# A change to a kernel

A Trainium2 kernel in raw Bass. Each change is traced through the code before it is run; then its result is given, and at the end why.

## The inputs

From the reference program:

~~~python
D_MODEL = 1024
BATCH = 1
SEQ = 2048
DEPTH = 1
CHUNK = 64
N_META = 16
HEAD_DIM = 64
A_HEADS = 8
A_KV_HEADS = 2
A_WINDOW = 128
A_WINDOW_CHUNKS = A_WINDOW // CHUNK
B_HEADS = 8
B_KV_RANK = 128
IDX_HEADS = 8
IDX_DIM = 64
TOPK_MAX = 256
B_Q_BLOCK = 64
D_FF = -(-8 * D_MODEL // (3 * 256)) * 256
DEEPNORM_ALPHA = (2 * DEPTH) ** 0.25
DEEPNORM_BETA = (8 * DEPTH) ** -0.25
A_Q = A_HEADS * HEAD_DIM
A_KV = A_KV_HEADS * HEAD_DIM
B_Q = B_HEADS * HEAD_DIM
IN_COLS = (A_Q, A_KV, A_KV, B_Q, B_KV_RANK, IDX_HEADS * IDX_DIM, IDX_DIM, IDX_HEADS, 2 * D_MODEL)
IN_WIDTH = sum(IN_COLS)
kernel_name = "hybrid_swa_sink_dsa_gated_deepnorm"
_drawn_inputs = setup_inputs
def setup_inputs(seed: int = 0) -> dict:
    key = jax.random.key(seed)
    ks = jax.random.split(key, 24)
    def nrm(k, shape, scale):
        return jax.random.normal(k, shape, jnp.float32) * scale
    beta = DEEPNORM_BETA
    return {
        "x": nrm(ks[0], (BATCH, SEQ, D_MODEL), 1.0),
        "meta_tokens": nrm(ks[1], (N_META, D_MODEL), 1.0),
        "ln0_g": 1.0 + nrm(ks[2], (D_MODEL,), 0.02),
        "ln0_b": nrm(ks[3], (D_MODEL,), 0.02),
        "w_in": nrm(ks[4], (DEPTH, D_MODEL, IN_WIDTH), D_MODEL ** -0.5),
        "b_gate": nrm(ks[5], (DEPTH, 2 * D_MODEL), 0.02),
        "kv_norm_g": 1.0 + nrm(ks[6], (DEPTH, B_KV_RANK), 0.02),
        "w_uk": nrm(ks[7], (DEPTH, B_HEADS, B_KV_RANK, HEAD_DIM), B_KV_RANK ** -0.5),
        "w_uv": nrm(ks[8], (DEPTH, B_HEADS, B_KV_RANK, HEAD_DIM), B_KV_RANK ** -0.5),
        "k_idx_g": 1.0 + nrm(ks[9], (DEPTH, IDX_DIM), 0.02),
        "k_idx_b": nrm(ks[10], (DEPTH, IDX_DIM), 0.02),
        "sinks": nrm(ks[11], (DEPTH, A_HEADS), 0.5),
        "w_o_a": nrm(ks[12], (DEPTH, A_Q, D_MODEL), A_Q ** -0.5 * beta),
        "w_o_b": nrm(ks[13], (DEPTH, B_Q, D_MODEL), B_Q ** -0.5 * beta),
        "w_out": nrm(ks[14], (DEPTH, D_MODEL, D_MODEL), D_MODEL ** -0.5 * beta),
        "ln1_g": 1.0 + nrm(ks[15], (DEPTH, D_MODEL), 0.02),
        "ln1_b": nrm(ks[16], (DEPTH, D_MODEL), 0.02),
        "w_ff_gate": nrm(ks[17], (DEPTH, D_MODEL, D_FF), D_MODEL ** -0.5),
        "w_ff_up": nrm(ks[18], (DEPTH, D_MODEL, D_FF), D_MODEL ** -0.5),
        "w_ff_down": nrm(ks[19], (DEPTH, D_FF, D_MODEL), D_FF ** -0.5 * beta),
        "ln2_g": 1.0 + nrm(ks[20], (DEPTH, D_MODEL), 0.02),
        "ln2_b": nrm(ks[21], (DEPTH, D_MODEL), 0.02),
    }
def setup_inputs(seed=0):
    import zlib
    import numpy as np
    out = dict(_drawn_inputs(seed))
    spreads = {}
    factors = {'meta_tokens': 8.0,
     'b_gate': 8.0,
     'kv_norm_g': 8.0,
     'k_idx_g': 5.134,
     'k_idx_b': 6.364,
     'sinks': 8.0,
     'ln1_g': 2.748,
     'ln1_b': 2.729,
     'ln2_g': 2.953,
     'ln2_b': 2.749}
    for name, (base, spread) in spreads.items():
        noise = np.random.default_rng([zlib.crc32(name.encode()), seed]).standard_normal(out[name].shape)
        drawn = base * np.exp(spread * noise) if base else spread * noise
        out[name] = __import__('jax').numpy.asarray(drawn.astype(out[name].dtype))
    for name, factor in factors.items():
        out[name] = (out[name] * factor).astype(out[name].dtype)
    return out
~~~

## The kernel

This version passes the check below. Parts that the changes do not touch are left out, as marked.

~~~python
from contextlib import ExitStack
import concourse.bass as bass
from concourse import mybir
ALU = mybir.AluOpType
ACT = mybir.ActivationFunctionType
AX = mybir.AxisListType.X
F32 = mybir.dt.float32
F32R = mybir.dt.float32r
I32 = mybir.dt.int32
BF16 = mybir.dt.bfloat16
P = 128
D = 1024
KT = D // P
SEQ = 2048
META = 16
# ... lines 16 to 22 left out
GROUP = 512
NG = SEQ // GROUP
TPG = GROUP // P
ALPHA = 2.0 ** 0.25
PAD = CHUNK
LP = L + PAD
BIG = 1e37
START = 1
# ... lines 31 to 34 left out
FIRST_CHUNKS, KEY_CHUNKS = [4, 5, 10, 15, 11, 12, 13, 14], 4
# ... lines 36 to 53 left out
CELL, NPASS, RING, LEAD, NORM_AT = 4 * GROUP, 2, 4, 3, [2, 4, 6, 8]
def f32(ap):
    return ap.bitcast(F32)
class Scope(ExitStack):
# ... lines 58 to 60 left out
    def sb(self, name, shape, dt=F32):
        return self.enter_context(self.nc.sbuf_tensor(f"{self.tag}_{name}", shape, dt))
    def ps(self, name, shape):
        return self.enter_context(self.nc.psum_tensor(f"{self.tag}_{name}", shape, F32))
    def sem(self, name):
        self.all_sems.append(self.enter_context(self.nc.semaphore(f"{self.tag}_{name}")))
        return self.all_sems[-1]
    def begin(self, sp):
        for sem in self.all_sems:
            sp.sem_inc(sem, START)
    def sems(self, name, n=2):
        return [self.sem(f"{name}{i}") for i in range(n)]
# ... lines 73 to 115 left out
UNITS, LOADS = unit_order()
# ... lines 117 to 125 left out
def project_and_select(nc, x, meta_tokens, ln0_g, ln0_b, w_in, b_gate, kv_norm_g, k_idx_g, k_idx_b, h0, proj, v_nat, h_kept, c_kept, dist_kept, late_score, w_uk, wuk_t):
    c_nat_kept, c_hi_kept, c_lo_kept = c_kept
    with Scope(nc, "pj") as s:
        h_hi, h_lo = [s.sb(f"h_hi{u}", [P, KT, GROUP], F32R) for u in range(2)], [s.sb(f"h_lo{u}", [P, KT, GROUP], F32R) for u in range(2)]
        ident = s.sb("ident", [P, P])
        raw = [s.sb(f"raw{u}", [P, KT, P]) for u in range(2)]
# ... lines 132 to 134 left out
        of_units = (s.sems("w_loaded"), s.sem("hi_ready"), s.sem("lo_ready"), s.sem("acc_ready"), s.sem("acc_copied"), s.sems("stored", 3), s.sems("h_loaded"),
                    s.sem("g_loaded"), s.sem("key_loaded"), s.sem("nat_ready"), s.sem("square_ready"), s.sem("var_ready"), s.sem("rstd_ready"),
                    s.sem("norm_ready"), s.sem("back_ready"), s.sem("key_hi"), s.sem("key_lo"), s.sem("v_stored"), s.sems("n_stored"), s.sems("c_stored"))
# ... lines 138 to 143 left out
        with Scope(nc, "ln") as a:
# ... lines 145 to 162 left out
            x_loaded, w_loaded = a.sems("x_loaded"), a.sems("w_loaded", len(FIRST_CHUNKS))
            var_ready, rstd_ready, centered, scaled, h_ready = a.sem("var_ready"), a.sem("rstd_ready"), a.sem("centered"), a.sem("scaled"), a.sem("h_ready")
            h_stored = a.sems("h_stored", 3)
            turned_ready, hi_ready, lo_ready = a.sem("turned_ready"), a.sem("hi_ready"), a.sem("lo_ready")
# ... lines 167 to 185 left out
            with nc.Block() as block:
# ... lines 187 to 269 left out
                def _(dve):
# ... lines 271 to 288 left out
                    def low_part(i):
                        n = TOKENS[i][1]
                        dve.wait_ge(hi_ready, i + 1 + START)
                        dve.tensor_tensor(split_of(h_lo, hm_lo, i), turned[i % 2][:, :, 0:n], f32(split_of(h_hi, hm_hi, i)), ALU.subtract).then_inc(lo_ready, 1)
# ... lines 293 to 329 left out
                def _(act):
# ... lines 331 to 338 left out
                    def high_part(i):
                        n, g = TOKENS[i][1], i // TPG
                        act.wait_ge(turned_ready, i + 1 + START)
                        if g in (2, 3):
                            act.wait_ge(acc_ready, NF * (g - 1) + START)
                            act.wait_ge(kept_stored[g - 2], 32 + START)
                        act.activation(split_of(h_hi, hm_hi, i), turned[i % 2][:, :, 0:n], ACT.Copy).then_inc(hi_ready, 1)
# ... lines 346 to 370 left out
        with Scope(nc, "se") as a:
            w_hi, w_lo = [first_hi, a.sb("w_hi", [P, KT, P], F32R)], [first_lo, a.sb("w_lo", [P, KT, P], F32R)]
# ... lines 373 to 438 left out
            with nc.Block() as block:
                @block.sync
                def _(sp):
# ... lines 442 to 462 left out
                    def load_qi(t):
                        sp.wait_ge(qi_lo, t + START)
                        cols = slice(t * P + PAD + META, t * P + PAD + META + P)
# ... lines 466 to 468 left out
                    def store_row(u):
                        chunk, g, k = UNITS[u]
# ... lines 471 to 491 left out
                    for n in range(FIRST_STEP, LAST_STEP + 1):
                        m = n + IDX_AHEAD
                        for u in units_in(n):
                            chunk, g, k = UNITS[u]
# ... lines 496 to 521 left out
                def _(pool):
# ... lines 523 to 527 left out
                    def low_part(k, quarters=range(4)):
                        for e in quarters:
                            if e == 0:
                                pool.wait_ge(hi_ready, k + 1 + START)
                            of = slice(2 * e, 2 * e + 2)
                            last = pool.tensor_tensor(w_lo[k % 2][:, of, :], raw[k % 2][:, of, :], f32(w_hi[k % 2][:, of, :]), ALU.subtract)
                            if e == 3:
                                last.then_inc(lo_ready, 1)
# ... lines 536 to 660 left out
                def _(pe):
# ... lines 662 to 677 left out
                    def piece(u, c):
                        chunk, g, k = UNITS[u]
# ... lines 680 to 693 left out
                    def index(m, b):
# ... lines 695 to 702 left out
                        for a in range(0, wb, 512):
                            n = min(512, wb - a)
                            cols = slice(a0 + a, a0 + a + n)
# ... lines 706 to 729 left out
                def _(act):
                    def high_part(k):
                        if k == 1:
                            act.wait_ge(first_loaded[1], 16 + START)
                        else:
                            act.wait_ge(w_loaded[k % 2], 16 * (k // 2) + START)
                            act.wait_ge(acc_ready, LAST_OF_LOAD[k - 2] + 1 + START)
                        act.activation(w_hi[k % 2][:, :, :], raw[k % 2][:, :, :], ACT.Copy).then_inc(hi_ready, 1)
                    def evacuate(u):
                        chunk, g, k = UNITS[u]
# ... lines 740 to 1025 left out
def attention(nc, proj, v_nat, wuk_t, w_uv, sinks, attn, c_kept, dist_kept, score, done_with):
    c_nat_kept, c_hi_kept, c_lo_kept = c_kept
    with Scope(nc, "at") as s:
# ... lines 1029 to 1067 left out
        id_ready, const_ready, w_loaded, c_loaded = s.sem("id_ready"), s.sem("const_ready"), s.sem("w_loaded"), s.sems("c_loaded")
# ... lines 1069 to 1134 left out
        with nc.Block() as block:
            @block.sync
            def _(sp):
# ... lines 1138 to 1140 left out
                cols = slice(PAD + META, PAD + META + P)
# ... lines 1142 to 1159 left out
                def load_qb(t):
                    sp.wait_ge(misc_ready, misc_at["absorbed", t - 1, 1] + 1 + START)
                    cols = slice(t * P + PAD + META, t * P + PAD + META + P)
                    sp.dma_start(qb[:, :, :], proj[R_QB:R_QB + 512, cols].rearrange("(j p) c -> p j c", p=P)).then_inc(qb_loaded, 16)
                def load_window(t):
                    sp.wait_ge(stats_a, t + START)
                    cols = slice(t * P + PAD + META, t * P + PAD + META + P)
# ... lines 1167 to 1342 left out
            def _(pe):
# ... lines 1344 to 1351 left out
                def logits(n, b):
# ... lines 1353 to 1361 left out
                    for a in range(0, wb, 512):
                        m = min(512, wb - a)
                        cols = slice(a0 + a, a0 + a + m)
# ... lines 1365 to 1587 left out
            def _(dve):
                def latent(n, b):
# ... lines 1590 to 1603 left out
                    if b + 1 == len(blocks(t)):
                        dve.drain()
                        dve.sem_inc(u_ready, 1)
                def low_absorbed(t, n):
                    dve.wait_ge(ql_hi_ready, 2 * t + n + 1 + START)
                    dve.tensor_tensor(of_parity(ql_lo[t % 2], n), misc[:, :].rearrange("p (j q) -> p j q", j=4),
                                      f32(of_parity(ql_hi[t % 2], n)), ALU.subtract).then_inc(misc_free, 1)
                def window(t, n):
# ... lines 1612 to 1621 left out
                    dve.tensor_tensor(u_a[:, 4 * n:4 * n + 4, :].rearrange("p (j e) c -> p e j c", e=2),
                                      big_l[i % 2][:, :].rearrange("p (e j c) -> p e j c", e=2, j=2)[:, :, :, 0:WA],
                                      dist_a[:, :].rearrange("p (a b c) -> p a b c", a=1, b=1).to_broadcast([P, 2, 2, WA]),
                                      ALU.subtract).then_inc(log_free, 1)
# ... lines 1626 to 1683 left out
                def distances(t):
# ... lines 1685 to 1687 left out
                    dve.scalar_tensor_tensor(out=d[:, w - P:w], in0=query_key[:, w - P:w], scalar=float(-P * t), in1=d[:, w - P:w],
                                             op0=ALU.subtract, op1=ALU.max, reverse0=True)
# ... lines 1690 to 1732 left out
                dve.wait_ge(w_loaded, 16 * 5 + START)
# ... lines 1734 to 1741 left out
                dve.sem_inc(const_ready, 1)
# ... lines 1743 to 1761 left out
def mix_and_ffn(nc, proj, attn, h0, h1_turned_d, h1_nat, comb, f_kept, down_comb, w_o_a, w_o_b, w_out, ln1_g, ln1_b, w_gate, w_up, w_down,
                ln2_g, ln2_b, out, outer):
    with Scope(nc, "ff") as s:
# ... lines 1765 to 1778 stand in the diff
            gates_all, turned_all = r.sb("gates", [P, 4, GROUP]), r.sb("turned", [P, 4, GROUP])
        f_q = [s.sb(f"f_q{u}", [P, FT // 2, GROUP]) for u in range(5)]
        rest = s.sb("rest", [P, 2 * len(PRODUCTS) * CELL - 5 * FT // 2 * GROUP])
        raw_all = s.sb("raw", [P, 3 * KT * 2 * P])
# ... lines 1783 to 1789 left out
        w_hi, w_lo = [[w_all[:, e, u * D:u * D + D] for u in range(2)] for e in range(2)]
        gates = [gates_all[:, 2 * u:2 * u + 2, :] for u in range(2)]
        fstage = resid_all[:, 2:4, :].rearrange("p a (b c) -> p (a b) c", c=GROUP)
        fsums = resid_all[:, 4:7, :].rearrange("p a (b c) -> p (a b) c", c=GROUP)
# ... lines 1794 to 1807 stand in the diff
        mix_ready, mix_hi_ready, mix_lo_ready = s.sem("mix_ready"), s.sem("mix_hi_ready"), s.sem("mix_lo_ready")
        pair_free = s.sems("pair_free", TPG)
        sums_ready = s.sem("sums_ready")
        var_ready, rstd_ready = s.sem("var_ready"), s.sem("rstd_ready")
        h1_ready, h1_turned, h1_stored, nat_stored = s.sem("h1_ready"), s.sem("h1_turned"), s.sem("h1_stored"), s.sem("nat_stored")
        job_loaded, job_done, job_stored = s.sems("job_loaded"), s.sem("job_done"), s.sems("job_stored")
        h_loaded, h_hi_ready, h_lo_ready = s.sems("h_loaded"), s.sem("h_hi_ready"), s.sem("h_lo_ready")
        raw_loaded, sum_ready, f_hi_ready, f_lo_ready = s.sems("raw_loaded", 3), s.sems("sum_ready"), s.sem("f_hi_ready"), s.sem("f_lo_ready")
        product_ready, snapped, corner_ready, silu_ready, feat_ready = (s.sem("product_ready"), s.sem("snapped"), s.sem("corner_ready"),
                                                                        s.sem("silu_ready"), s.sem("feat_ready"))
        feat_stored = s.sems("feat_stored", 3)
        fsum_ready, fsum_stored = s.sem("fsum_ready"), s.sems("fsum_stored", 4)
        fq_loaded, b_loaded, resid_loaded = s.sems("fq_loaded", 5), s.sems("b_loaded", RING), s.sems("resid_loaded")
# ... lines 1821 to 1832 stand in the diff
        order = []
        for g in range(NG):
# ... lines 1835 to 1849 left out
        Z, X, W = 0, 2, 4
# ... lines 1851 to 1868 left out
        def h_source(p, q, e):
            ks = slice(2 * e, 2 * e + 2)
            late = slice(4 + 2 * e, 6 + 2 * e)
            return {"A11": h1_turned_d[2 * p][:, ks, :], "A12": h1_turned_d[2 * p][:, late, :], "S2": comb[p, 3][:, ks, :], "S1": comb[p, 0][:, ks, :],
                    "S3": comb[p, 2][:, ks, :], "A22": comb[p, 1][:, ks, :], "S4": h1_turned_d[2 * p + 1][:, late, :]}[PRODUCTS[q]]
        def b_source(q, k):
            even, odd = w_down[2 * k * P:2 * k * P + P, :], w_down[2 * k * P + P:2 * k * P + 2 * P, :]
            return {"A11": even[:, 0:GROUP], "A12": odd[:, 0:GROUP], "S2": down_comb[3][:, k, :], "S1": down_comb[0][:, k, :], "S3": down_comb[2][:, k, :],
                    "S4": odd[:, GROUP:D], "A22": down_comb[1][:, k, :]}[DOWN[q]]
# ... lines 1878 to 1881 left out
        with nc.Block() as block:
            @block.sync
# ... lines 1884 to 1906 stand in the diff
                            sp.wait_ge(job_stored[u], 16 * len(range(u, many, 2)) + START)
                def load_job(i):
                    kind, p, k = JOBS[i]
# ... lines 1910 to 1916 stand in the diff
                        sp.wait_ge(h1_stored, NG * 32 * TPG + START)
                    for u in range(2):
                        if kind == "h":
                            src = h1_turned_d[2 * p + u].rearrange("p (b k) c -> p b k c", b=2)[:, :, k, :]
                        else:
                            src = w_down[2 * k * P:2 * k * P + 2 * P, u * GROUP:u * GROUP + GROUP].rearrange("(b p) c -> p b c", p=P)
                        sp.dma_start(dst[:, 2 * u:2 * u + 2, :], src).then_inc(job_loaded[i % 2], 16)
                def store_job(i):
                    kind, p, k = JOBS[i]
                    src = job_m[i % 2] if i < TPG else job_f
                    to = comb[p] if kind == "h" else down_comb
                    sp.wait_ge(job_done, i + 1 + START)
                    sp.dma_start(to[:, :, k, :].rearrange("t p c -> p t c"), src).then_inc(job_stored[i % 2], 16)
                def load_h(piece):
                    p, q, e = piece // (2 * NQ), piece // 2 % NQ, piece % 2
                    if piece >= 2:
                        sp.wait_ge(h_lo_ready, piece - 1 + START)
# ... lines 1934 to 1939 stand in the diff
                    sp.dma_start(hstage[e], h_source(p, q, e)).then_inc(h_loaded[e], 16)
                def load_raw(j):
                    it, m = divmod(j, 2)
# ... lines 1943 to 1949 stand in the diff
                    c = it % NI * 2 * P
                    sp.dma_start(raw_f[j % 3], (w_up if m else w_gate).rearrange("(k p) c -> p k c", p=P)[:, :, c:c + 2 * P]).then_inc(raw_loaded[j % 3], 16)
# ... lines 1952 to 1968 left out
                def load_b(d):
                    p, q, k = of_step(d)
                    if d >= RING:
                        sp.wait_ge(b_lo_ready, d - RING + 1 + START)
                    else:
                        sp.wait_ge(f_lo_ready, f_step(NPASS * NI - 2, NQ - 1, 1) + 1 + START)
                    if d == 0:
                        jobs_stored(len(JOBS))
# ... lines 1977 to 2002 stand in the diff
                        if g == NG - 1 and c in (3, 6):
                            load_h(2 * c // 3 - 2)
# ... lines 2005 to 2008 left out
                for step in range(F_STEPS):
# ... lines 2010 to 2021 left out
                    if (p, i) in job_of:
                        if r == 3:
                            load_job(JOBS.index(job_of[p, i]))
                        if r == 11:
                            store_job(JOBS.index(job_of[p, i]))
# ... lines 2027 to 2036 left out
                    if it == NPASS * NI - 1:
# ... lines 2038 to 2043 left out
                        if r == 8:
                            for d in range(RING):
                                load_b(d)
                sp.wait_ge(product_ready, F_STEPS + START)
                for d in range(D_STEPS):
                    p, q, k = of_step(d)
                    n = NQ * p + q
                    if d + RING < D_STEPS:
                        load_b(d + RING)
# ... lines 2053 to 2070 left out
                    sp.wait_ge(out_stored[h], 16 * TPG * NPASS + START)
            @block.gpsimd
            def _(pool):
# ... lines 2074 to 2082 stand in the diff
                def inverse_root(stage, a):
# ... lines 2084 to 2090 stand in the diff
                    pool.drain()
                    pool.tensor_tensor(b12, b22, b12, ALU.subtract)
                    pool.drain()
                    pool.tensor_tensor(b22, b22, b11, ALU.subtract)
                    pool.drain()
                    pool.tensor_tensor(b21, b21, b22, ALU.subtract)
                    pool.drain()
                    pool.sem_inc(job_done, 1)
                def low_weight(step):
                    it, q, m = split_step(step)
                    pool.wait_ge(f_hi_ready, step + 1 + START)
                    pool.tensor_tensor(ring[:, step % RING, 1, :].rearrange("p (k c) -> p k c", c=P), f_operand(it, q, m),
                                       f32(ring[:, step % RING, 0, :]).rearrange("p (k c) -> p k c", c=P), ALU.subtract).then_inc(f_lo_ready, 1)
# ... lines 2104 to 2122 stand in the diff
                for step in range(2, LEAD):
                    low_weight(step)
                for step in range(F_STEPS):
# ... lines 2126 to 2130 left out
                    if divmod(it, NI) in job_of and r == 7:
                        combine(JOBS.index(job_of[divmod(it, NI)]))
# ... lines 2133 to 2141 left out
                        inverse_root(NG + 2 * p - 1, NORM_AT.index(k))
                for a in range(TPG):
# ... lines 2144 to 2158 stand in the diff
                        act.wait_ge(w_used[1], use1(g - 1, KT - 1) + 1 + START)
                    act.activation(att_hi[:, k, :], att[:, k, :], ACT.Copy).then_inc(att_hi_ready, 1)
                def high_mix(g, n):
                    act.wait_ge(mix_ready, KT * g + n + 1 + START)
                    act.activation(mix_hi[:, n, :], mixed[n % 2], ACT.Copy).then_inc(mix_hi_ready, 1)
                def turned_h1(g, a):
                    last = g == NG - 1
# ... lines 2166 to 2171 stand in the diff
                        end = act.activation(dst[b].rearrange("p (k c) -> p k c", c=P), bank[:, 2 * pair + b, :].rearrange("p (k c) -> p k c", c=P), ACT.Copy)
                    end.then_inc(pair_free[pair], 1)
                    act.drain()
                    for b in range(2):
                        act.dma_start(h1_turned_d[g][:, 4 * b:4 * b + 4, a * P:a * P + P], dst[b].rearrange("p (k c) -> p k c", c=P)).then_inc(h1_stored, 16)
# ... lines 2177 to 2187 left out
                def high_h(piece):
                    p, q, e = piece // (2 * NQ), piece // 2 % NQ, piece % 2
                    act.wait_ge(h_loaded[e], 16 * (piece // 2 + 1) + START)
                    if p:
                        act.wait_ge(product_ready, f_step(NI * p - 1, q, 1) + 1 + START)
                    elif q < 3:
                        act.wait_ge(att_lo_ready, KT * NG + START)
                        act.wait_ge(w_used[1], use1(NG - 1, KT - 1) + 1 + START)
                    elif q < 6:
                        act.wait_ge(w_used[1], use1(NG - 1, 2 * KT - 1) + 1 + START)
                    else:
                        act.wait_ge(mix_lo_ready, KT * NG + START)
                        act.wait_ge(h1_stored, (NG - 1) * 32 * TPG + START)
                    act.activation(hop[q][0][:, 2 * e:2 * e + 2, :], hstage[e], ACT.Copy).then_inc(h_hi_ready, 1)
                def high_weight(step):
# ... lines 2203 to 2205 left out
                        act.wait_ge(raw_loaded[j % 3], 16 * (j // 3 + 1) + START)
                    else:
# ... lines 2208 to 2213 stand in the diff
                    act.wait_ge(product_ready, step + 1 + START)
                    if it:
                        act.wait_ge(feat_ready, (4 * it - 1 if q == 0 else 4 * it if q == 2 else 4 * it + 1) + START)
                    elif q == 4:
                        act.wait_ge(feat_ready, 1 + START)
                    act.activation(snap[:, 2 * m + (q == 2), :], bank[:, Z + m, :], ACT.Copy).then_inc(snapped, 1)
                def silu(it, nth, c):
                    if c == 0:
                        if it == 1:
                            act.wait_ge(nat_stored, 16 * NG + START)
                        elif it:
                            act.wait_ge(feat_stored[c], 16 * (it - 1) + START)
                            act.wait_ge(fsum_ready, 4 * (it - 1) + START)
                    elif it:
# ... lines 2228 to 2230 left out
                    elif c == 3:
                        act.wait_ge(h1_stored, 32 * TPG * NG + START)
                    if nth == 2:
                        act.wait_ge(product_ready, f_step(it, 5, 0) + 1 + START)
                        src = bank[:, Z, :]
                    else:
                        act.wait_ge(corner_ready, 6 * it + {0: 1, 1: 3, 3: 5}[nth] + START)
                        src = snap[:, int(nth == 3), :]
                    act.activation(quadrant(it, c), src, ACT.Silu).then_inc(silu_ready, 1)
                def high_a(d):
# ... lines 2241 to 2243 left out
                    if d < RING:
                        act.wait_ge(f_lo_ready, F_STEPS + START)
                    else:
                        act.wait_ge(d_used, d - RING + 1 + START)
                    act.activation(a_ring[:, d % RING, 0, :], d_operand(n, k), ACT.Copy).then_inc(a_hi_ready, 1)
                def high_b(d):
                    act.wait_ge(b_loaded[d % RING], 16 * (d // RING + 1) + START)
                    if d < RING:
                        act.wait_ge(product_ready, F_STEPS - RING + d + 1 + START)
                    else:
                        act.wait_ge(d_used, d - RING + 1 + START)
                    act.activation(ring[:, d % RING, 0, :], b_raw[:, d % RING, :], ACT.Copy).then_inc(b_hi_ready, 1)
                def store_out(p, h, a):
                    act.wait_ge(h2_ready, TPG * (2 * p + h) + a + 1 + START)
# ... lines 2258 to 2268 stand in the diff
                        high_block(g, n + 2)
                        a = turned_behind(g, n)
# ... lines 2271 to 2277 left out
                    for c in range(KT):
                        if g + 1 < NG:
                            high_att(g + 1, c)
                        high_block(g, KT + c + 2)
# ... lines 2282 to 2291 left out
                for step in range(F_STEPS + 2):
# ... lines 2293 to 2306 left out
                    if LEAD + 1 <= step + LEAD < F_STEPS and step + LEAD >= RING:
# ... lines 2308 to 2310 left out
                    if it == 0 and r == 12:
                        store_h1(NG - 1)
                        for n, v in enumerate((ln2_g, ln2_b)):
                            act.dma_start(ln[n][:, :], v.to_broadcast([P, D])).then_inc(ln_loaded, 16)
# ... lines 2315 to 2335 left out
            def _(dve):
                def low_att(g, k):
                    dve.wait_ge(att_hi_ready, KT * g + k + 1 + START)
                    dve.tensor_tensor(att_lo[:, k, :], att[:, k, :], f32(att_hi[:, k, :]), ALU.subtract).then_inc(att_lo_ready, 1)
                def mix(g, n):
# ... lines 2341 to 2343 left out
                    dve.wait_ge(w_used[u], use1(g, n) + 1 + START)
# ... lines 2345 to 2347 left out
                    dve.sem_inc(gates_used[u], 1)
                    dve.sem_inc(pair_free[pair], 1)
# ... lines 2350 to 2362 left out
                def normalize(stage, tile, a, done):
# ... lines 2364 to 2369 left out
                    dve.scalar_tensor_tensor(out=tile[:, a, :], in0=tile[:, a, :], scalar=mean_var[:, a, 0:1], in1=ln[0][:, :],
                                             op0=ALU.subtract, op1=ALU.mult)
# ... lines 2372 to 2376 left out
                def low_h(piece):
                    q, e = piece // 2 % NQ, piece % 2
                    dve.wait_ge(h_hi_ready, piece + 1 + START)
                    dve.tensor_tensor(hop[q][1][:, 2 * e:2 * e + 2, :], hstage[e], f32(hop[q][0][:, 2 * e:2 * e + 2, :]), ALU.subtract).then_inc(h_lo_ready, 1)
                def weight_sums(it, m):
# ... lines 2382 to 2390 left out
                    dve.tensor_tensor(a21, a11, a21, ALU.subtract).then_inc(sum_ready[m], 1)
                    dve.wait_ge(f_lo_ready, f_step(it, 0, m) + 1 + START)
                    dve.drain()
                    dve.tensor_tensor(a11, s1, a11, ALU.subtract).then_inc(sum_ready[m], 1)
                    dve.drain()
                def last_sum(it, m):
                    b = raw_f[(2 * it + m) % 3]
                    dve.wait_ge(f_lo_ready, f_step(it, 1, m) + 1 + START)
                    dve.tensor_tensor(b[:, 4:8, 0:P], b[:, 4:8, 0:P], b[:, 0:4, 0:P], ALU.subtract).then_inc(sum_ready[m], 1)
# ... lines 2400 to 2415 left out
                def low_a(d):
                    p, q, k = of_step(d)
                    dve.wait_ge(a_hi_ready, d + 1 + START)
                    dve.tensor_tensor(a_ring[:, d % RING, 1, :], d_operand(NQ * p + q, k), f32(a_ring[:, d % RING, 0, :]), ALU.subtract).then_inc(a_lo_ready, 1)
                def feature_sum(it, j):
                    a11, a22, a12, a21 = [quadrant(it, c) for c in range(4)]
                    s1, s3, s2, s4 = [fsums[:, c, :] for c in range(4)]
                    out_to, x, y, op = ((s1, a21, a22, ALU.add), (s3, a11, a21, ALU.subtract), (s2, s1, a11, ALU.subtract), (s4, a12, s2, ALU.subtract))[j]
                    if it:
                        dve.wait_ge(fsum_stored[j], 16 * it + START)
                    elif j == 0:
# ... lines 2427 to 2429 left out
                def gather(p, q, a):
# ... lines 2431 to 2439 left out
                    src = bank[:, (0 if q in (0, 2, 4, 6) else TPG) + a, :]
                    dve.drain()
                    if first:
# ... lines 2443 to 2448 stand in the diff
                    mix(0, n)
                dve.wait_ge(ln_loaded, 32 + START)
# ... lines 2451 to 2462 stand in the diff
                weight_sums(0, 1)
                for piece in range(2, 6):
                    low_h(piece)
# ... lines 2466 to 2535 left out
            def _(pe):
                def weights(u, use):
                    pe.wait_ge(hi_ready[u], use + 1 + START)
                    pe.wait_ge(lo_ready[u], use + 1 + START)
                def turned(dst, u, first, count, hi, lo, hi_first, waits=None):
# ... lines 2541 to 2547 left out
                def mix(g, n):
# ... lines 2549 to 2552 left out
                    turned(bank[:, 2 * pair + 1, :], n % 2, 4, 4, att_hi, att_lo, 4, KT * g + 4 if n == 0 else None).then_inc(w_used[n % 2], 1)
                def natural(u, first, last_one, hi, lo, at, order=range(TPG), free=None):
# ... lines 2555 to 2563 left out
                    if last_one:
                        pe.drain()
                        pe.sem_inc(w_used[u], 1)
                    else:
                        last.then_inc(w_used[u], 1)
# ... lines 2569 to 2584 left out
                def product(step):
# ... lines 2586 to 2605 left out
                    dst = bank[:, {0: Z, 1: X, 2: Z, 3: W, 4: Z, 5: Z, 6: W}[q] + m, :]
# ... lines 2607 to 2645 left out
def build(nc, x, meta_tokens, ln0_g, ln0_b, w_in, b_gate, kv_norm_g, w_uk, w_uv, k_idx_g, k_idx_b, sinks, w_o_a, w_o_b,
          w_out, ln1_g, ln1_b, w_ff_gate, w_ff_up, w_ff_down, ln2_g, ln2_b, out, phases=4):
# ... lines 2648 to 2655 left out
    with Scope(nc, "out") as outer:
# ... lines 2657 to 2664 left out
        if phases > 3:
            h1_turned = nc.dram_tensor("h1_turned", (NG, P, KT, GROUP), F32, kind="Internal").ap()
# ... lines 2667 to 2688 left out
~~~

## The check

Each version is built for the chip and then run in the instruction-level simulator with its race detector on. The run must end, and the outputs must be finite and agree with the reference within bounds. A version can fail by a data race, a semaphore race, a deadlock, NaN or inf, wrong values, a read of memory that it has not written, or a refusal by the build. The simulator fills memory that was never written with NaN and refuses most reads of bytes that still belong to an earlier tile.

## Change 1, to the kernel above

~~~diff
--- before.py
+++ after.py
@@ -1765,14 +1765,15 @@
         ident = s.sb("ident", [P, P])
         ln = [s.sb(f"ln{n}", [P, D]) for n in range(2)]
         resid_all = s.sb("resid", [P, 2 * TPG, D])
-        ring = s.sb("ring", [P, RING, 2, GROUP], F32R)
         sum1 = s.sb("sum1", [P, 2, GROUP])
         snap = s.sb("snap", [P, 4, GROUP])
         spare = s.sb("spare", [P, GROUP])
         bank = s.ps("bank", [P, 8, GROUP])
         with Scope(nc, "ff_rounded") as r:
+            ring = r.sb("ring", [P, RING, 2, GROUP], F32R)
             pairs = [r.sb(f"pair{q}", [P, 2, 4, GROUP], F32R) for q in range(len(PRODUCTS))]
             a_ring = r.sb("a_ring", [P, RING, 2, GROUP], F32R)
+        w_o_first = s.sb("w_o", [P, KT // 2, D])
         with Scope(nc, "ff_mixing") as r:
             att = r.sb("att", [P, KT, GROUP])
             beneath = r.sb("beneath", [P, 10 * CELL])
@@ -1794,14 +1795,16 @@
         turned_to = [[turned_all[:, 2 * u + b, :] for b in range(2)] for u in range(2)]
         last_turned_to = [spare[:, :], fstage[:, 3, :]]
         raw = [raw_all[:, 4 * D + u * D:4 * D + u * D + D] for u in range(2)]
+        w_o_half = [w_o_first[:, :, :], raw_all[:, 0:4 * D].rearrange("p (k c) -> p k c", c=D)]
         part_a, part_b, mixed = snap[:, 0, :], snap[:, 1, :], [snap[:, 2 + u, :] for u in range(2)]
         hop = [[pairs[q][:, e, :, :] for e in range(2)] for q in range(len(PRODUCTS))]
         hstage = [resid_all[:, e, :].rearrange("p (k c) -> p k c", c=GROUP) for e in range(2)]
         job_f = resid_all[:, 0:2, :].rearrange("p a (b c) -> p (a b) c", c=GROUP)
-        job_m = [raw_all[:, 2 * u * D:2 * u * D + 2 * D].rearrange("p (a c) -> p a c", c=GROUP) for u in range(2)]
+        job_m = [turned_all[:, :, :], gates_all[:, :, :]]
         raw_f = [raw_all[:, u * 2 * D:u * 2 * D + 2 * D].rearrange("p (k c) -> p k c", c=2 * P) for u in range(3)]
         b_raw = raw_all[:, 4 * D:6 * D].rearrange("p (s c) -> p s c", c=GROUP)
         const_ready, ln_loaded = s.sem("const_ready"), s.sem("ln_loaded")
+        w_o_loaded = s.sems("w_o_loaded", KT // 2)
         w_loaded, hi_ready, lo_ready, w_used = s.sems("w_loaded"), s.sems("hi_ready"), s.sems("lo_ready"), s.sems("w_used")
         att_loaded, att_hi_ready, att_lo_ready, h0_loaded = s.sems("att_loaded"), s.sem("att_hi_ready"), s.sem("att_lo_ready"), s.sem("h0_loaded")
         gates_loaded, gates_used = s.sems("gates_loaded"), s.sems("gates_used")
@@ -1821,12 +1824,15 @@
         a_hi_ready, a_lo_ready, b_hi_ready, b_lo_ready = s.sem("a_hi_ready"), s.sem("a_lo_ready"), s.sem("b_hi_ready"), s.sem("b_lo_ready")
         d_used, d_sums, added = s.sem("d_used"), s.sem("d_sums"), s.sem("added")
         h2_ready, out_stored = s.sem("h2_ready"), outer.all_sems
-        LOADED1 = 4 * 32 + 4 * 16
         def use1(g, b):
             return KT * g + b // 2
-        def loaded1(g, b):
-            i = b // 2
-            return LOADED1 * g + (32 * (i + 1) if i < 4 else 128 + 16 * (i - 3))
+        def loaded1(g, c):
+            return 16 * (KT // 2 * g + c // 2 + 1)
+        def block_parts(b):
+            dst = slice(0, KT // 2), slice(KT // 2, KT)
+            return [(d, h[:, :, b * P:b * P + P]) for d, h in zip(dst, w_o_half)]
+        def as_k(t):
+            return t.rearrange("p (k c) -> p k c", c=P)
         def turned_behind(g, n):
             a = n - 1
             return a if g and 0 <= a < TPG else None
@@ -1884,23 +1890,25 @@
             def _(sp):
                 s.begin(sp)
                 outer.begin(sp)
-                cols = lambda w, c: w.rearrange("(k p) c -> p k c", p=P)[:, :, c * P:c * P + P]
-                as_k = lambda t: t.rearrange("p (k c) -> p k c", c=P)
-                def chunk(u, use, parts):
-                    sp.wait_ge(lo_ready[u], use + START)
-                    for dst, src in parts:
-                        sp.dma_start(dst, src).then_inc(w_loaded[u], 16)
-                def load_w_o(g, n):
-                    u = n % 2
-                    chunk(u, use1(g, n), [(as_k(raw[u])[:, 0:4, :], cols(w_o_a, n)), (as_k(raw[u])[:, 4:8, :], cols(w_o_b, n))])
+                def load_w_o(quarter):
+                    c = slice(2 * quarter * P, 2 * quarter * P + 2 * P)
+                    for dst, src in zip(w_o_half, (w_o_a, w_o_b)):
+                        sp.dma_start(dst[:, :, c], src.rearrange("(k p) c -> p k c", p=P)[:, :, c]).then_inc(w_o_loaded[quarter], 16)
                 def load_gates(g, n):
                     u = n % 2
                     sp.wait_ge(gates_used[u], 4 * g + n // 2 + START)
+                    if g == NG - 1:
+                        sp.wait_ge(job_stored[1], 16 + START)
                     for b in range(2):
                         row = n * P + R_GATE + b * D
                         sp.dma_start(gates[u][:, b, :], proj[row:row + P, g * GROUP + PAD + META:(g + 1) * GROUP + PAD + META]).then_inc(gates_loaded[u], 16)
                 def load_w_out(g, c):
-                    chunk(c % 2, use1(g, KT + c), [(raw[c % 2], w_out[c * P:c * P + P, :])])
+                    u = c % 2
+                    if c >= 2:
+                        sp.wait_ge(lo_ready[u], use1(g, KT + c) + START)
+                    elif g:
+                        sp.wait_ge(lo_ready[u], use1(g - 1, 2 * KT - 2 + c) + 1 + START)
+                    sp.dma_start(raw[u], w_out[c * P:c * P + P, :]).then_inc(w_loaded[u], 16)
                 def jobs_stored(many):
                     for u in range(2):
                         if many > u:
@@ -1910,7 +1918,12 @@
                     dst = job_m[i % 2] if i < TPG else job_f
                     if i < TPG:
                         jobs_stored(i - 1)
-                        sp.wait_ge(h1_stored, 2 * 32 * TPG + START)
+                        if i % 2:
+                            for u in range(2):
+                                sp.wait_ge(gates_used[u], 4 * (3 + i // 2) + START)
+                            sp.wait_ge(h1_stored, 2 * 32 * TPG + START)
+                        else:
+                            sp.wait_ge(h1_stored, (2 + i // 2) * 32 * TPG + START)
                     else:
                         jobs_stored(i)
                         sp.wait_ge(h_lo_ready, 2 * NQ * (2 if i >= LATE_JOBS else 1) + START)
@@ -1934,6 +1947,7 @@
                     if piece == 0:
                         sp.wait_ge(nat_stored, 16 * (NG - 1) + START)
                         sp.wait_ge(h1_stored, (NG - 1) * 32 * TPG + START)
+                    if piece == 4:
                         jobs_stored(TPG)
                     if piece == 2 * NQ:
                         jobs_stored(LATE_JOBS)
@@ -1943,7 +1957,8 @@
                     if j >= 3:
                         sp.wait_ge(f_lo_ready, f_step((j - 3) // 2, NQ - 1, (j - 3) % 2) + 1 + START)
                     elif j < 2:
-                        jobs_stored(TPG)
+                        for u in range(2):
+                            sp.wait_ge(lo_ready[u], use1(NG - 1, KT - 2 + u) + 1 + START)
                     else:
                         for u in range(2):
                             sp.wait_ge(lo_ready[u], KT * NG + START)
@@ -1977,26 +1992,28 @@
                     sp.dma_start(b_raw[:, d % RING, :], b_source(q, k)).then_inc(b_loaded[d % RING], 16)
                 def load_resid(p, h):
                     sp.dma_start(resid[h].rearrange("p a d -> p (a d)"), h1_nat[2 * p + h]).then_inc(resid_loaded[h], 16)
-                load_w_o(0, 0)
-                load_w_o(0, 1)
+                load_w_o(0)
                 load_gates(0, 0)
                 load_gates(0, 1)
+                load_w_o(1)
                 for n, v in enumerate((ln1_g, ln1_b)):
                     sp.dma_start(ln[n][:, :], v.to_broadcast([P, D])).then_inc(ln_loaded, 16)
+                load_w_o(2)
+                load_w_o(3)
                 for g in range(NG):
                     for n in range(2 if g == 0 else 0, KT):
-                        if g == NG - 1 and n == 4:
-                            store_job(TPG - 1)
-                        load_w_o(g, n)
                         if n % 2:
                             load_gates(g, n - 1)
                             load_gates(g, n)
+                        if n in (2, 4):
+                            load_w_out(g, n // 2 - 1)
                     for c in range(KT):
-                        load_w_out(g, c)
-                        if g == 2 and c % 2:
-                            load_job(c // 2)
-                            if c >= 3:
-                                store_job(c // 2 - 1)
+                        if c >= 2:
+                            load_w_out(g, c)
+                        if g >= 2 and c in (0, 1):
+                            load_job(2 * g - 4 + c)
+                        if g >= 2 and c in (4, 5):
+                            store_job(2 * g - 8 + c)
                         if g == NG - 1 and c == 1:
                             load_raw(0)
                             load_raw(1)
@@ -2074,9 +2091,15 @@
                 pool.memset(half[:, :], -0.5)
                 make_identity(nc, pool, ident, const_ready)
                 pool.drain()
-                def low_part(u, use):
-                    pool.wait_ge(hi_ready[u], use + 1 + START)
-                    pool.tensor_tensor(w_lo[u], raw[u], f32(w_hi[u]), ALU.subtract).then_inc(lo_ready[u], 1)
+                def low_part(g, b):
+                    u = b % 2
+                    pool.wait_ge(hi_ready[u], use1(g, b) + 1 + START)
+                    if b < KT:
+                        for d, src in block_parts(b):
+                            last = pool.tensor_tensor(as_k(w_lo[u])[:, d, :], src, as_k(f32(w_hi[u]))[:, d, :], ALU.subtract)
+                        last.then_inc(lo_ready[u], 1)
+                    else:
+                        pool.tensor_tensor(w_lo[u], raw[u], f32(w_hi[u]), ALU.subtract).then_inc(lo_ready[u], 1)
                 def low_mix(g, n):
                     pool.wait_ge(mix_hi_ready, KT * g + n + 1 + START)
                     pool.tensor_tensor(mix_lo[:, n, :], mixed[n % 2], f32(mix_hi[:, n, :]), ALU.subtract).then_inc(mix_lo_ready, 1)
@@ -2084,7 +2107,7 @@
                     pool.wait_ge(var_ready, TPG * stage + a + 1 + START)
                     pool.tensor_tensor(rstd[:, a:a + 1], var_eps[:, a:a + 1], half[:, :], ALU.pow).then_inc(rstd_ready, 1)
                 def combine(i):
-                    t = job_m[i % 2] if i < TPG else job_f
+                    t = job_f
                     b11, b21, b12, b22 = [t[:, c, :] for c in range(4)]
                     pool.wait_ge(job_loaded[i % 2], 32 * (i // 2 + 1) + START)
                     pool.tensor_tensor(b11, b12, b11, ALU.subtract)
@@ -2104,19 +2127,19 @@
                 def low_b(d):
                     pool.wait_ge(b_hi_ready, d + 1 + START)
                     pool.tensor_tensor(ring[:, d % RING, 1, :], b_raw[:, d % RING, :], f32(ring[:, d % RING, 0, :]), ALU.subtract).then_inc(b_lo_ready, 1)
-                low_part(0, use1(0, 0))
-                low_part(1, use1(0, 1))
+                low_part(0, 0)
+                low_part(0, 1)
                 for g in range(NG):
                     for n in range(KT):
                         if g and n < TPG:
                             inverse_root(g - 1, n)
-                        low_part(n % 2, use1(g, n + 2))
+                        low_part(g, n + 2)
                         low_mix(g, n)
                     for c in range(KT):
-                        if KT + c + 2 < 2 * KT or g + 1 < NG:
-                            low_part(c % 2, use1(g, KT + c + 2))
-                        if g == 2 and c % 2:
-                            combine(c // 2)
+                        if c + 2 < KT:
+                            low_part(g, KT + c + 2)
+                        elif g + 1 < NG:
+                            low_part(g + 1, c + 2 - KT)
                         if g == NG - 1 and c == 4:
                             low_weight(0)
                             low_weight(1)
@@ -2144,15 +2167,23 @@
                     inverse_root(NG + 2 * NPASS - 1, a)
             @block.scalar
             def _(act):
-                def high_part(u, use, loaded):
-                    act.wait_ge(w_loaded[u], loaded + START)
-                    act.wait_ge(w_used[u], use + START)
-                    act.activation(w_hi[u], raw[u], ACT.Copy).then_inc(hi_ready[u], 1)
                 def high_block(g, b):
-                    if b < 2 * KT:
-                        high_part(b % 2, use1(g, b), loaded1(g, b))
-                    elif g + 1 < NG:
-                        high_part(b % 2, use1(g + 1, b - 2 * KT), loaded1(g + 1, b - 2 * KT))
+                    if b >= 2 * KT:
+                        g, b = g + 1, b - 2 * KT
+                    if g == NG:
+                        return
+                    u = b % 2
+                    if b < KT:
+                        if g == 0:
+                            act.wait_ge(w_o_loaded[b // 2], 32 + START)
+                        act.wait_ge(w_used[u], use1(g, b) + START)
+                        for d, src in block_parts(b):
+                            last = act.activation(as_k(w_hi[u])[:, d, :], src, ACT.Copy)
+                        last.then_inc(hi_ready[u], 1)
+                    else:
+                        act.wait_ge(w_loaded[u], loaded1(g, b - KT) + START)
+                        act.wait_ge(w_used[u], use1(g, b) + START)
+                        act.activation(w_hi[u], raw[u], ACT.Copy).then_inc(hi_ready[u], 1)
                 def high_att(g, k):
                     act.wait_ge(att_loaded[k // 4], 16 * (g + 1) + START)
                     if g:
@@ -2166,6 +2197,8 @@
                     dst = last_turned_to if last else turned_to[a % 2]
                     if g or a:
                         act.wait_ge(h1_stored, 32 * (TPG * g + a) + START)
+                    if g == 2 and a == 0:
+                        act.wait_ge(job_stored[0], 16 + START)
                     pair = pair_at["turn", g, a][0]
                     for b in range(2):
                         act.wait_ge(h1_turned, 2 * TPG * g + 2 * a + b + 1 + START)
@@ -2208,6 +2241,9 @@
                         act.wait_ge(sum_ready[m], 4 * it + {"S1": 1, "S3": 2, "S2": 3, "S4": 4}[PRODUCTS[q]] + START)
                     if step >= RING:
                         act.wait_ge(product_ready, step - RING + 1 + START)
+                    else:
+                        for u in range(2):
+                            act.wait_ge(lo_ready[u], use1(NG - 1, KT - 2 + u) + 1 + START)
                     act.activation(ring[:, step % RING, 0, :].rearrange("p (k c) -> p k c", c=P), f_operand(it, q, m), ACT.Copy).then_inc(f_hi_ready, 1)
                 def snapshot(step):
                     it, q, m = split_step(step)
@@ -2258,11 +2294,11 @@
                     row = (2 * p + h) * GROUP + a * P
                     act.dma_start(out[0, row:row + P, :], resid[h][:, a, :]).then_inc(out_stored[h], 16)
                 load_att(0)
-                high_part(0, use1(0, 0), loaded1(0, 0))
+                high_block(0, 0)
                 for k in range(KT):
                     high_att(0, k)
                     if k == 1:
-                        high_part(1, use1(0, 1), loaded1(0, 1))
+                        high_block(0, 1)
                 load_h0(0)
                 for g in range(NG):
                     for n in range(KT):
@@ -2443,6 +2479,18 @@
                         dve.scalar_tensor_tensor(out=part, in0=part, scalar=ALPHA, in1=src, op0=ALU.mult, op1=ALU.add).then_inc(added, 1)
                     else:
                         dve.tensor_tensor(part, src, part, ALU.add).then_inc(added, 1)
+                def combine(i):
+                    b11, b21, b12, b22 = [job_m[i % 2][:, c, :] for c in range(4)]
+                    dve.wait_ge(job_loaded[i % 2], 32 * (i // 2 + 1) + START)
+                    dve.tensor_tensor(b11, b12, b11, ALU.subtract)
+                    dve.drain()
+                    dve.tensor_tensor(b12, b22, b12, ALU.subtract)
+                    dve.drain()
+                    dve.tensor_tensor(b22, b22, b11, ALU.subtract)
+                    dve.drain()
+                    dve.tensor_tensor(b21, b21, b22, ALU.subtract)
+                    dve.drain()
+                    dve.sem_inc(job_done, 1)
                 for k in range(KT):
                     low_att(0, k)
                 for n in range(KT):
@@ -2451,12 +2499,16 @@
                 for g in range(NG - 1):
                     for k in range(KT):
                         low_att(g + 1, k)
+                        if g == 2 and k in (2, 4):
+                            combine(k // 2 - 1)
                     add1(g)
                     for a in range(TPG):
                         normalize(g, resid[g % 2], a, h1_ready)
                         mix(g + 1, a)
                     for n in range(TPG, KT):
                         mix(g + 1, n)
+                combine(2)
+                combine(3)
                 low_h(0)
                 low_h(1)
                 weight_sums(0, 0)
~~~

### Trace

1. The hunks in order.
- Allocation: `ring` moves into scope `ff_rounded`; `w_o_first` [P,4,1024] fp32 is new, between the two scopes.
- Views: `w_o_half` = `w_o_first` and `raw_all[0:4D]`; `job_m` moves from `raw_all` to `turned_all`/`gates_all`; four semaphores `w_o_loaded`.
- - Helpers: `loaded1` now counts only w_out; `block_parts` is new and `as_k` moves here from SP.
- SP: w_o is loaded once, in quarters; `load_w_out` has new waits; jobs 0-3 are rescheduled; `jobs_stored(TPG)` moves from piece 0 to piece 4; `load_raw` waits on `lo_ready`.
- Pool: `low_part(g, b)`; jobs 0-3 leave it.
- ACT: `high_block` rewritten; extra waits in `turned_h1` and `high_weight`.
- DVE: a `combine`, called for jobs 0-3.

2. Layout. `ring` is 4·2·512·4 = 16384 bytes and `w_o_first` is 4·1024·4 = 16384 bytes. With `ff_rounded` closed, `w_o_first` falls on the bytes of `ring`, and `att` on `pairs[0]`. `att` 16 KiB, `beneath` 80 KiB, `gates` 8 and `turned` 8 make 112 KiB, the size of seven pairs; so `pairs[6]` high lies on `gates_all` and low on `turned_all`. `f_q` plus `rest` is also 112 KiB. The total does not grow.

3. Can `ring` be written while w_o is still read? First writers are `high_weight` steps 0-3. They wait `lo_ready[u] >= use1(3, 6+u)+1` = 28 plus START, for both u. Each u gets 8 uses a group, so 28 is the low part of blocks 6 and 7 of group 3, the last w_o readers; ACT's own reads precede them through `hi_ready`. Later `ring` writers follow these. Closed by that wait.

4. The other half, `raw_all[0:4D]`, must stay intact through all four groups. `job_m` has left it, and `raw[u]` starts at 4D. The next writers are `load_raw(0)` and `(1)`, on 0:2D and 2D:4D; they wait the same 28 on both u. `a_ring` shares bytes with this region only in the down stage, after `f_lo_ready` reaches F_STEPS. Closed.

5. Loading w_o. Quarter q covers columns 256q to 256q+255; two DMAs add 32 to `w_o_loaded[q]`. Block b reads columns 128b on, inside quarter b//2, after `32 + START` at g == 0. Later groups follow on the same ACT queue. `as_k(w_hi[u])[:, 0:4]` gets w_o_a and `[:, 4:8]` w_o_b, as the old DMA placement did. The two activations increment only on the second: does this publish the first? The Trainium skill's PSUM page calls the ScalarE queue strict FIFO and says attached updates fire on completion. Each Pool share subtracts on its own partitions, and its instruction completes only after all eight cores, so the last low part covers the first.

6. w_out counts. `loaded1(g,c)` is 16·(4g+c//2+1): g=0,c=0 gives 16; g=2,c=3 gives 160; g=3,c=7 gives 256. Sixteen w_out loads per u give 256, matching. `load_w_out(g,c)` with c>=2 waits 8g+4+c//2, exactly the low part of c-2. With c<2 and g>0 it waits 8g, the end of group g-1; at g=0 `raw` is untouched. The loads stand at n=2 and 4, ahead of ACT's blocks 8 and 9 at n=6 and 7.

7. Pool and ACT block order. Pool runs b=0,1, then n gives 2..9, c=0..5 gives 10..15, c=6,7 gives 0,1 of the next group. ACT's `high_block` maps 16,17 to the same and returns at g == NG. Counts per u agree.

8. Jobs 0 and 1. At g=2, c=0 job 0 writes `turned_all` after `h1_stored >= 256`, so groups 0 and 1 have left it and the sources exist. At c=1 job 1 writes `gates_all` after both `gates_used >= 12`, three groups of four. Next writers: `turned_h1(2,0)` waits `job_stored[0] >= 16`; `load_gates(3,n)` waits `job_stored[1] >= 16`. `turned_h1(2,1..3)` follows on the same queue. Closed.

9. Jobs 2 and 3. Job 2 waits `jobs_stored(1)` and `h1_stored >= 384`, so group 2 has left `turned_all`; group 3 uses `last_turned_to`, elsewhere. Job 3 waits `jobs_stored(2)` and `gates_used >= 16`, after the last mix. Could `pairs[6]` overwrite them before they are stored? Its first writers are pieces 12 and 13; ACT waits `h_loaded` for these, which SP issues after piece 4, where `jobs_stored(TPG)` now stands. DVE's low part follows `h_hi_ready`. Closed.

10. May pieces 0-3 skip that wait? They are products 0 and 1. `weight_sums` overwrites `a11` after product 0's low part, and `last_sum` overwrites rows 4:8, columns 0:P after product 1's. That identifies them as A11 and A12, whose sources are `h1_turned_d`, not `comb`. The list itself is left out, but these lines agree. Piece 0 still waits for `nat_stored` and `h1_stored` 384.

11. Deadlock, g=2. DVE calls `combine(0)` after `low_att(3,2)`. SP loaded jobs 0 and 1 at c=0,1; gates are done because DVE has passed mix(2,7). ACT reaches `high_att(3,2)` after blocks 10 and 11, w_out 2 and 3, loaded before `store_job(0)` at c=4. `store_job(1)` at c=5 needs `low_att(3,4)`, hence ACT past block 13, w_out 5, which the same trip loads before the store. No cycle.

12. Deadlock, g=3. `combine(2)` and `(3)` follow mix(3,7). SP loads these jobs at c=0,1: `turned_h1(2,3)` is at ACT's n=4, and gates 16 comes from mixes already behind DVE. `load_h(0)` at c=3 no longer waits for jobs stored at c=4,5, which would have locked. `load_h(2)` at c=6 waits `low_h(0)`, after both combines; both loads precede it. No cycle.

13. `job_done` is now raised by DVE for four jobs and by Pool later. Can they be confused? `load_job(4)` waits `jobs_stored(4)`, which follows `job_done` 4, and Pool's `combine` waits that load. The increments are ordered. `job_loaded` thresholds are 32 and 64 for jobs 0-3.

14. DVE's `combine` has a drain between every dependent pair and before `sem_inc`; all operands are fp32 SBUF on full partitions, at most two inputs, same start quadrant. Legal. Algebra is the Pool's. On Pool, `t = job_f` serves the remaining jobs, since 0-3 are no longer called there.

15. Weighing. No fault was found. The riskiest access is job data in `gates_all`, shared with gate loads and `pairs[6]`; it closes by `sp.wait_ge(job_stored[1], 16 + START)`, the `gates_used` wait, and `jobs_stored(TPG)` at piece 4. Remaining doubt lies in the call positions left out. The forecast is a pass.

Verdict before the run: it passes the check (chance of passing: 86 in 100).

### Result

The version passed the check. It also gave the right result on a Trainium2 chip.

## Why change 1 passed

A near version failed with a semaphore race:

~~~text
SemaphoreRace: Activation (I-26517) waits for semaphore $236 ff_w_o_loaded >= 33, which can be met by SP (I-23999) (incremented it to 17), SP (I-24000) (incremented it to 33) and also by SP (I-24013) (incremented it to 113), SP (I-24014) (incremented it to 129): on hardware the wait may pass after either.
~~~

From that version to this one:

~~~diff
--- before.py
+++ after.py
@@ -1805,5 +1805,5 @@
         b_raw = raw_all[:, 4 * D:6 * D].rearrange("p (s c) -> p s c", c=GROUP)
         const_ready, ln_loaded = s.sem("const_ready"), s.sem("ln_loaded")
-        w_o_loaded = s.sem("w_o_loaded")
+        w_o_loaded = s.sems("w_o_loaded", KT // 2)
         w_loaded, hi_ready, lo_ready, w_used = s.sems("w_loaded"), s.sems("hi_ready"), s.sems("lo_ready"), s.sems("w_used")
         att_loaded, att_hi_ready, att_lo_ready, h0_loaded = s.sems("att_loaded"), s.sem("att_hi_ready"), s.sem("att_lo_ready"), s.sem("h0_loaded")
@@ -1894,5 +1894,5 @@
                     c = slice(2 * quarter * P, 2 * quarter * P + 2 * P)
                     for dst, src in zip(w_o_half, (w_o_a, w_o_b)):
-                        sp.dma_start(dst[:, :, c], src.rearrange("(k p) c -> p k c", p=P)[:, :, c]).then_inc(w_o_loaded, 16)
+                        sp.dma_start(dst[:, :, c], src.rearrange("(k p) c -> p k c", p=P)[:, :, c]).then_inc(w_o_loaded[quarter], 16)
                 def load_gates(g, n):
                     u = n % 2
@@ -1948,4 +1948,5 @@
                         sp.wait_ge(nat_stored, 16 * (NG - 1) + START)
                         sp.wait_ge(h1_stored, (NG - 1) * 32 * TPG + START)
+                    if piece == 4:
                         jobs_stored(TPG)
                     if piece == 2 * NQ:
@@ -2175,5 +2176,5 @@
                     if b < KT:
                         if g == 0:
-                            act.wait_ge(w_o_loaded, 32 * (b // 2 + 1) + START)
+                            act.wait_ge(w_o_loaded[b // 2], 32 + START)
                         act.wait_ge(w_used[u], use1(g, b) + START)
                         for d, src in block_parts(b):
~~~

The reported race is gone because each quarter of w_o has its own semaphore. SP issues `load_w_o(0)` to `load_w_o(3)` with no wait between them on w_o completion, two DMAs of 16 each, so all eight can be in flight together. ACT's first read of a quarter is guarded by `act.wait_ge(w_o_loaded[b // 2], 32 + START)`. After the first raise by `START`, only that quarter's two DMAs raise the semaphore, 32 in all, so 33 can mean only that both halves have landed.

The near version put all eight increments on one `w_o_loaded` and waited for `32 * (b // 2 + 1) + START`. For blocks 0 and 1 that is 33, the wait in the message. I-23999 and I-24000 bring the count to 17 and 33, which fits quarter 0. I-24013 and I-24014 bring it to 113 and 129, and 129 = 8·16 + 1, so likely quarter 3. Later DMAs could therefore meet a wait meant for quarter 0.

The diff holds a second repair, which the message does not report: `jobs_stored(TPG)` moves from piece 0 to piece 4. By the printed code, the near version's SP would wait at c=3 of group 3, in `load_h(0)`, for jobs 2 and 3, which SP itself stores only at c=4 and 5. That is the lock named in step 12, so passing needed this line as well.

The deciding rule is the message's, and the Trainium skill's DMA page supports it: SDMA engines finish independently, and two DMAs in flight on one semaphore can fill each other's count. No chip run of the near version is shown.

The trace in hindsight. The forecast was right. Step 5 decided it: it gives quarter q two DMAs that "add 32 to `w_o_loaded[q]`" and matches block b to quarter b//2. It does not say that all eight loads overlap, or that a shared cumulative count would be ambiguous, so the main risk was closed by its count and not by its reason. Step 15 ranks the `gates_all` reuse first instead.

The recounts agree: 28 for the last w_o use, 256 for w_out, 12 and 16 for gates, pieces 12 and 13 as the first for `pairs[6]`.

Step 10 rested on the left-out `PRODUCTS` list, and steps 11 and 12 partly on left-out call positions. The pass settles these doubts for the simulator, and the chip run gave the right result.

To carry over. When a change issues several DMA loads ahead and waits for them one group at a time, check that each group in flight has its own semaphore and that its wait counts every increment of that semaphore that is ordered neither after the wait nor after the increments it counts. A cumulative threshold on a shared one can be met by later loads.
